# A change to a kernel

A Trainium2 kernel in Tile. Each change is traced through the code before it is run; then its result is given, and at the end why.

## The inputs

From the reference program:

~~~python
D_MODEL = 1024
BATCH = 1
SEQ = 128
DEPTH = 1
DEC_BATCH = 1
DEC_SEQ = 1024
PAST_LEN = 128
GRID_W = 64
HEAD_DIM = 64
N_HEADS = 4
ATTN_W = N_HEADS * 2 * HEAD_DIM
LRU_W = D_MODEL // 4
LRU_BLOCKS = 4
LRU_BW = LRU_W // LRU_BLOCKS
CONV_W = 4
FOURIER_W = D_MODEL // 4
FOURIER_GROUPS = 4
FOURIER_GW = FOURIER_W // FOURIER_GROUPS
MIX_W = ATTN_W + LRU_W + FOURIER_W
IN_W = 3 * ATTN_W + 2 * LRU_W + FOURIER_W
FFN_HIDDEN = -(-8 * D_MODEL // (3 * 256)) * 256
ROPE_BASE = 10000.0
RG_C = 8.0
Q_BLOCK = 128
EPS = 1e-6
kernel_name = "hybrid_diff_lru_fourier_prefix_dit_step"
_drawn_inputs = setup_inputs
def setup_inputs(seed: int = 0) -> dict:
    key = jax.random.key(seed)
    ks = jax.random.split(key, 26)
    f32 = jnp.float32
    D = D_MODEL
    def nrm(k, shape, s=1.0):
        return jax.random.normal(k, shape, f32) * s
    a_c = jax.random.uniform(ks[23], (DEPTH, 2, LRU_W), f32, minval=0.9, maxval=0.999)
    s = a_c ** (1.0 / RG_C)
    lru_lambda = jnp.log(s) - jnp.log1p(-s)
    return {
        'x_prompt': nrm(ks[0], (BATCH, SEQ, D)),
        'x_sample': nrm(ks[1], (DEC_BATCH, DEC_SEQ, D)),
        'cache_k': nrm(ks[2], (DEC_BATCH, DEPTH, PAST_LEN, N_HEADS, 2, HEAD_DIM)),
        'cache_v': nrm(ks[3], (DEC_BATCH, DEPTH, PAST_LEN, N_HEADS, 2 * HEAD_DIM)),
        'state_lru': nrm(ks[4], (DEC_BATCH, DEPTH, 2, LRU_W), 0.5),
        'c': nrm(ks[5], (DEC_BATCH, D)),
        'c_ctx': nrm(ks[6], (D,)),
        'w_mod': nrm(ks[7], (DEPTH, D, 6 * D), 0.5 * D ** -0.5),
        'b_mod': nrm(ks[8], (DEPTH, 6 * D), 0.01),
        'g_pre_mix': 1.0 + nrm(ks[9], (DEPTH, D), 0.05),
        'g_post_mix': 1.0 + nrm(ks[10], (DEPTH, D), 0.05),
        'g_pre_ffn': 1.0 + nrm(ks[11], (DEPTH, D), 0.05),
        'g_post_ffn': 1.0 + nrm(ks[12], (DEPTH, D), 0.05),
        'w_in': nrm(ks[13], (DEPTH, D, IN_W), D ** -0.5),
        'w_out': nrm(ks[14], (DEPTH, MIX_W, D), MIX_W ** -0.5),
        'w_lambda': nrm(ks[15], (DEPTH, 4, HEAD_DIM), 0.1),
        'g_subln': 1.0 + nrm(ks[16], (DEPTH, 2 * HEAD_DIM), 0.05),
        'conv_w': nrm(ks[17], (DEPTH, CONV_W, LRU_W), CONV_W ** -0.5),
        'conv_b': nrm(ks[18], (DEPTH, LRU_W), 0.01),
        'lru_wa': nrm(ks[19], (DEPTH, 2, LRU_BLOCKS, LRU_BW, LRU_BW), LRU_BW ** -0.5),
        'lru_ba': nrm(ks[20], (DEPTH, 2, LRU_W), 0.01),
        'lru_wx': nrm(ks[21], (DEPTH, 2, LRU_BLOCKS, LRU_BW, LRU_BW), LRU_BW ** -0.5),
        'lru_bx': nrm(ks[22], (DEPTH, 2, LRU_W), 0.01),
        'lru_lambda': lru_lambda,
        'w_gate_up': nrm(ks[24], (DEPTH, D, 2 * FFN_HIDDEN), D ** -0.5),
        'w_down': nrm(ks[25], (DEPTH, FFN_HIDDEN, D), FFN_HIDDEN ** -0.5),
    }
def setup_inputs(seed=0):
    import zlib
    import numpy as np
    out = dict(_drawn_inputs(seed))
    spreads = {}
    factors = {'cache_k': 6.989,
     'cache_v': 5.817,
     'state_lru': 4.466,
     'g_post_mix': 3.618,
     'g_pre_ffn': 2.936,
     'g_post_ffn': 4.088,
     'w_lambda': 2.893,
     'g_subln': 6.435,
     'lru_ba': 46.308,
     'lru_bx': 8.0}
    for name, (base, spread) in spreads.items():
        noise = np.random.default_rng([zlib.crc32(name.encode()), seed]).standard_normal(out[name].shape)
        drawn = base * np.exp(spread * noise) if base else spread * noise
        out[name] = __import__('jax').numpy.asarray(drawn.astype(out[name].dtype))
    for name, factor in factors.items():
        out[name] = (out[name] * factor).astype(out[name].dtype)
    return out
~~~

## The kernel

This version passes the check below. Parts that the changes do not touch are left out, as marked.

~~~python
import math
from collections import deque
import numpy as np
import concourse.bass as bass
import concourse.tile as tile
from concourse import mybir
F32 = mybir.dt.float32
F32R = mybir.dt.float32r
AF = mybir.ActivationFunctionType
OP = mybir.AluOpType
AX = mybir.AxisListType
PSUM = bass.MemoryType.PSUM
P = 128
D = 1024
NL = 1024
NP = 128
T = NL + NP
NT = T // P
KT = D // P
CW = 384
# ... lines 21 to 26 stand in the diff
RG_C = 8.0
GAP = 3
TL = NL + GAP + NP
LCH = TL // 3
UNITS = [("xf", 0, 0), ("xf", 1, 0), ("k", 0, 0), ("k", 0, 1), ("k", 1, 0), ("k", 1, 1),
         ("q", 0, 0), ("q", 0, 1), ("xr", 0, 0), ("gr", 0, 0), ("xr", 1, 0), ("gr", 1, 0),
         ("q", 1, 0), ("q", 1, 1)]
_BASE = {"xr": 1536, "gr": 1792, "xf": 2048}
NU = len(UNITS)
_V = {}
# ... lines 37 to 43 left out
def _tables():
# ... lines 45 to 50 left out
    t["dft_l"] = dl.reshape(4, 2, P, 256).transpose(2, 0, 1, 3)
# ... lines 52 to 54 left out
    for b in range(2):
        s = slice(b * 64, b * 64 + 64)
# ... lines 57 to 69 left out
    ang = (rc[:, None, :] * inv[None, :, None]).astype(f32).reshape(32, NL)
# ... lines 71 to 74 left out
def _layout(inp):
# ... lines 76 to 79 left out
    cols = []
    for kind, u, p in UNITS:
        if kind in _BASE:
            cols.append(_BASE[kind] + u * P + r)
        else:
            cols.append((512 if kind == "k" else 0) + (4 * u + r % 4) * 64
                        + r // 64 * 32 + p * 16 + r // 4 % 16)
    w = a["w_in"][0]
    wu = w[:, np.concatenate(cols)].reshape(KT, P, 14, P).transpose(2, 1, 0, 3)
    o["w_in_u"] = wu.reshape(14, P, D)
# ... lines 90 to 97 stand in the diff
    o["w_mod1"] = wm[:, 2048:]
    col = lambda v: v.reshape(-1, P).T
    vec = [col(a["b_mod"][0]), col(a["g_pre_mix"][0]), col(a["g_post_mix"][0]),
           col(a["g_pre_ffn"][0]), col(a["g_post_ffn"][0]), col(a["g_subln"][0]),
           a["conv_w"][0].reshape(4, 2, P).transpose(2, 1, 0).reshape(P, 8),
           col(a["conv_b"][0]), col(a["lru_ba"][0]), col(a["lru_bx"][0]),
           col(a["lru_lambda"][0]), col(a["state_lru"][0, 0]),
           np.stack([a["c"][0].reshape(KT, P), a["c_ctx"].reshape(KT, P)], 2)
           .transpose(1, 0, 2).reshape(P, 16)]
    o["vec"] = np.concatenate(vec, 1)
    bd = np.zeros((P, 2, 2, 2, P), np.float32)
    for gi, n in enumerate(("lru_wa", "lru_wx")):
        for u in range(2):
            for b in range(2):
                s = slice(b * 64, b * 64 + 64)
                bd[s, :, gi, u, s] = a[n][0, :, 2 * u + b].transpose(1, 0, 2)
    o["lru_w"] = bd
    ck = a["cache_k"][0, 0].reshape(P, 8, 2, 2, 16).transpose(3, 2, 4, 1, 0).reshape(64, 8, P)
    o["cache_kt"] = np.concatenate([ck, ck], 0)
    o["cache_v"] = a["cache_v"][0, 0].reshape(P, 512)
    o["w_lambda"] = a["w_lambda"][0].reshape(1, 256)
# ... lines 119 to 132 left out
_OUTS = {"y": (T, D), "new_k": (P, 512), "new_v": (P, 512), "new_h": (2, 256)}
def _body(tc, nc, A):
    PE, ACT, DVE, POOL, SP = nc.tensor, nc.scalar, nc.vector, nc.gpsimd, nc.sync
    def pool(name, bufs=1, side="left", space=None, **kw):
        if space is not None:
            kw["space"] = space
        return tc.alloc_tile_pool(name=name, bufs=bufs, side=side, **kw)
    def rdma(eng, out, in_):
        f = lambda v: v.bitcast(F32) if v.dtype == F32R else v
        eng.dma_start(f(out), f(in_))
    def copy(eng, out, in_):
        if eng is ACT:
            ACT.activation(out, in_, AF.Copy)
        else:
            eng.tensor_copy(out, in_)
    def lo(out, x, hi, eng=DVE):
        eng.tensor_tensor(out, x, hi.bitcast(F32), op=OP.subtract)
    def rstd(out, ssq, n, eps_ap=None):
        POOL.tensor_scalar(out, ssq, 1.0 / n, EPS if eps_ap is None else eps_ap,
                           op0=OP.mult, op1=OP.add)
        POOL.tensor_tensor(out, out, mhalf[:, :out.shape[1]], op=OP.pow)
    def mm3(out, wh, wl, xh, xl, first, last):
        PE.matmul(out, wh, xl, start=first, stop=False)
        PE.matmul(out, wh, xh, start=False, stop=False)
        PE.matmul(out, wl, xh, start=False, stop=last)
    QH, QL, KH, KL = [tc.dram_tile([512, NL], F32, name=n) for n in ("QH", "QL", "KH", "KL")]
    VS = tc.dram_tile([T, 512], F32, name="VS")
    QHP, QLP, KHP, KLP = [tc.dram_tile([64, 8, P], F32, name=n) for n in ("QHP", "QLP", "KHP", "KLP")]
    MH = tc.dram_tile([D, T], F32, name="MH")
# ... lines 162 to 167 stand in the diff
    vec = cp.tile([P, NV], F32, name="vec")
    ident = cp.tile([P, P], F32, name="ident")
    mhalf = cp.tile([P, 16], F32, name="mhalf")
    M = cp.tile([P, 2, 48], F32, name="M")
    S1 = cp.tile([P, 2, KT], F32, name="S1")
    S2 = cp.tile([P, 2, KT], F32, name="S2")
    nlam = cp.tile([P, 1], F32, name="nlam")
    gsub = cp.tile([P, 1], F32, name="gsub")
    V = {k: vec[:, s:e] for k, (s, e) in _V.items()}
# ... lines 177 to 189 left out
    def load_x(t):
        n, i = divmod(t, 3)
        if i == 0:
            xch[n] = st.tile([P, 3, D], F32, name=f"x{n}", tag="x", bufs=4)
        xts[t] = xch[n][:, i]
        SP.dma_start(xts[t], A["x"][t * P:(t + 1) * P])
    def load_raw(i):
        raws[i] = wp.tile([P, D], F32, name=f"raw{i}", tag="raw", bufs=2)
        SP.dma_start(raws[i], A["w_in_u"][i])
# ... lines 199 to 201 left out
    def split_lo(i):
        r = raws.pop(i).rearrange("p (k c) -> p k c", c=P)
        lo(wsl[i][:, 1], r, wsl[i][:, 0])
    def split_hi(i):
        w = wsl[i] = wp.tile([P, 2, KT, P], F32R, name=f"w{i}", tag="w", bufs=4)
        copy(ACT, w[:, 0], raws[i].rearrange("p (k c) -> p k c", c=P))
    def mod_mm(bank, w, k):
        n = w.shape[1] // 4
        for j in range(4):
            PE.matmul(bank[32 * j:32 * j + 32, :n], cm[:, k], w[:, n * j:n * j + n],
                      start=(k == 0), stop=(k == KT - 1), tile_position=(0, 32 * j))
    def mod_rows(bank, pl, name, w):
        rows = pl.tile([P, 512], F32, name=f"rows{name}", tag="rows", bufs=1)
        copy(DVE, rows[:, :w], bank[:, :w])
        return rows
    def mod_cols(rows, name, c0, w, tag):
# ... lines 218 to 222 left out
        cs = slice(c0 // P, c0 // P + 4 * nb)
        bm = V["b_mod"][:, cs].rearrange("p (j b) -> p j b", b=nb)
        for r in range(2):
            DVE.tensor_tensor(M[:, r, cs].rearrange("p (j b) -> p j b", b=nb),
                              bv[:, :, :, r], bm, op=OP.add)
    SP.dma_start(vec, A["vec"])
    SP.dma_start(ident, A["ident"])
    POOL.memset(mhalf, -0.5)
    zero = st.tile([P, P], F32, name="zero")
    DVE.memset(zero, 0.0)
    POOL.memset(cm, 0.0)
    ACT.activation(cm[:, :, 0:2], V["cond"].rearrange("p (k r) -> p k r", r=2), AF.Silu)
    wm = {}
    def load_wm0(s, q):
        t = wm[s, q] = st.tile([P, 2, 2, 256], F32, name=f"wm{s}{q}", tag="wm", bufs=6)
        SP.dma_start(t.rearrange("p k g c -> p (k g c)"),
                     A["w_mod0"][s, :, D * q:D * (q + 1)])
    ssx = st.tile([P, NT], F32, name="ssx")
    rsx = st.tile([P, NT], F32, name="rsx")
    junk = hh[:, KT - 1, 0:D]
    def square_x(t):
        c = slice(t, t + 1)
        ACT.activation(junk, xts[t], AF.Square, accum_out=ssx[:, c])
        rstd(rsx[:, c], ssx[:, c], D)
    def norm_x(t):
        DVE.tensor_scalar(xts[t], xts[t], rsx[:, t:t + 1], None, op0=OP.mult)
    psu = [[s0.tile([P, 512], F32, name=f"pu{u}{n}") for n in range(NCH)] for u in range(2)]
    turned = {}
    def turn_x(n, k0, k1, u, m):
        b = turned[n, k0] = psu[u][m]
        for i in range(3):
            for k in range(k0, k1):
                PE.transpose(b[:, i * P:(i + 1) * P],
                             xts[3 * n + i][:, k * P:(k + 1) * P], ident)
    def take_x(n, k0, k1, eng):
        if n not in xT:
            xT[n] = st.tile([P, KT, CW], F32, name=f"xT{n}", tag="x", bufs=4)
        copy((DVE, ACT)[eng], xT[n][:, k0], turned[n, k0][:, :CW])
    us = {}
    def modulate(n, k):
        u = us[n, k] = st.tile([P, CW], F32, name=f"u{n}_{k}", tag="u", bufs=3)
        c0 = n * CW
        for a, b, r in ([(0, CW, 0)] if n < 2 else [(0, 256, 0), (256, CW, 1)]):
# ... lines 266 to 268 left out
            DVE.tensor_scalar(u[:, a:b], x, s, h, op0=OP.mult, op1=OP.add)
    def rest(n, k, eng):
        c = slice(n * CW, (n + 1) * CW)
        lo(hl[:, k, c], us.pop((n, k)), hh[:, k, c], (DVE, POOL)[eng])
    rows0 = {}
    def mod0_mm(s):
        bank = aux(f"mod0{s}", "a")
        for k in range(KT):
            w = wm.pop((s, k // 2)) if k % 2 else wm[s, k // 2]
            for j in range(4):
                PE.matmul(bank[32 * j:32 * j + 32, :P], cm[:, k],
# ... lines 280 to 282 left out
        copy(DVE, rows0[s], bank[:, :P])
    def mod0_cols(s):
        bt = aux(f"modt0{s}", "b")
        PE.transpose(bt[:, :P], rows0.pop(s), ident)
        ks = slice(2 * s, 2 * s + 2)
        v = lambda x: x.rearrange("p (g k) -> p g k", g=2)[:, :, ks]
        bv = bt[:, :P].rearrange("p (g j q) -> p g j q", g=2, j=2)
        for r in range(2):
            DVE.tensor_tensor(v(M[:, r, 0:16]), bv[:, :, :, r], v(V["b_mod"][:, 0:16]), op=OP.add)
            DVE.scalar_tensor_tensor(S1[:, r, ks], M[:, r, 8 + 2 * s:10 + 2 * s], 1.0,
                                     V["g_pre_mix"][:, ks], op0=OP.add, op1=OP.mult)
    def unit_step(n, k):
        for u in range(2):
            mm3(psu[u][n][:, :CW], wsl[u][:, 0, k], wsl[u][:, 1, k],
                hh[:, k, n * CW:(n + 1) * CW], hl[:, k, n * CW:(n + 1) * CW],
                k == 0, k == KT - 1)
    def warm(n):
        b = aux(f"warm{len(warmed)}", "b")
        warmed.append(b)
        for _ in range(n):
            PE.matmul(b[:, :P], zero, zero, start=True, stop=True)
    wl = st.tile([P, 4, 64], F32, name="wl")
    def load_lambda():
        src = A["w_lambda"]
        SP.dma_start(wl.rearrange("p a b -> p (a b)"),
                     bass.AP(tensor=src.tensor, offset=src.offset, ap=[[0, P], [1, 256]]))
    warmed = []
    issue = {"D": warm, "E": load_lambda, "X": load_x, "M": load_wm0, "L": load_raw, "Q": square_x, "N": norm_x, "T": turn_x,
             "C": take_x, "A": mod0_mm, "B": mod0_cols, "W": split_hi, "V": split_lo,
# ... lines 312 to 314 left out
    def mod_gen(mb):
        w = {}
        def load(i):
            s, k = divmod(i, KT)
            w[i] = mb.tile([P, D], F32, name=f"wmb{i}", tag="wmb", bufs=3)
            SP.dma_start(w[i], A["w_mod1"][k * P:(k + 1) * P, s * D:(s + 1) * D])
        for i in range(2):
            load(i)
        for _ in range(7):
            yield
        for s in range(4):
            bank = aux(f"modb{s}", "b")
            for k in range(KT):
# ... lines 328 to 330 left out
                mod_mm(bank, w.pop(i), k)
                yield
            rows = mod_rows(bank, mb, f"b{s}", 256)
            yield
            mod_cols(rows, f"b{s}", 2048 + s * D, 256, "b")
            yield
        for r in range(2):
            DVE.scalar_tensor_tensor(S2[:, r], M[:, r, 32:40], 1.0, V["g_pre_ffn"],
                                     op0=OP.add, op1=OP.mult)
        DVE.tensor_scalar(S2, S2, math.sqrt(D), None, op0=OP.mult)
        gt = mb.tile([P, 2, 2, KT], F32, name="gt")
        for g, (kk, n) in enumerate(((16, "g_post_mix"), (40, "g_post_ffn"))):
            for r in range(2):
                DVE.scalar_tensor_tensor(gt[:, g, r], M[:, r, kk:kk + 8], math.sqrt(D), V[n],
                                         op0=OP.mult, op1=OP.mult)
        yield
        bt = aux("gtt", "b")
        PE.transpose(bt[0:32, 0:P], gt.rearrange("p g r k -> p (g r k)"), ident)
        gs = mb.tile([32, P], F32, name="gs")
        copy(DVE, gs, bt[0:32, 0:P])
# ... lines 351 to 353 left out
    def store_mix(stage, k, src, parts=3, full=None):
        w = T // parts
        for q in range(parts):
            c = slice(q * w, (q + 1) * w)
            if full is None:
# ... lines 359 to 362 left out
            copy(ACT, mh, src[:, c])
            yield
            lo(ml, src[:, c], mh)
# ... lines 366 to 370 left out
    def fft_gen(f):
        ld = {}
        for n, shp in (("dft_g", [P, 2, P]), ("dft_p", [P, 2, P]), ("alt_row", [1, 256]),
                       ("alt_col", [P, 2]), ("dft_l", [P, 4, 2, 256])):
            ld[n] = f.tile(shp, F32, name=n)
            SP.dma_start(ld[n], A[n])
        dg, dp, dl = ld["dft_g"], ld["dft_p"], ld["dft_l"]
        for _ in range(5):
            yield
        g = f.tile([P, 4, 2, 256], F32, name="fg")
# ... lines 381 to 546 left out
    def rope_gen(f, isk, u, a, b):
# ... lines 548 to 562 left out
        for p_, (m, o, op) in enumerate(((a, b, OP.subtract), (b, a, OP.add))):
            for c0, c1 in ((0, HT), (HT, T)):
# ... lines 565 to 579 left out
                for (dst, dstp), t_ in ((dh, yh), (dl, yl)):
                    d4 = dst.rearrange("(u h q r) t -> u q r h t", u=2, h=4, q=2)[u, p_]
                    if e < w:
                        dp = dstp.rearrange("(q r) (u h) t -> u q r h t", u=2, q=2)[u, p_]
# ... lines 584 to 586 left out
    class Queue:
        def __init__(self, wait):
            self.wait, self.ready, self.items = wait, 0.0, deque()
        def step(self):
# ... lines 591 to 612 left out
    P_ = {}
    def evac(i, ps):
        kind, u, p = UNITS[i]
        src = ps[:, :, :CW]
        if kind == "xf":
            copy(DVE if u else ACT, xft[u].rearrange("p (n c) -> p n c", c=CW), src)
        elif kind == "xr":
            if u == 0:
# ... lines 621 to 625 left out
                rs = P_["res"] = pool("res", side="right")
# ... lines 627 to 662 left out
    DVE.tensor_reduce(dt, pr, axis=AX.X, op=OP.add)
    ACT.activation(dt, dt, AF.Exp)
    DVE.tensor_tensor(nlam, dt[:, 1:2], dt[:, 0:1], op=OP.subtract)
    DVE.tensor_scalar(nlam, nlam, LI, None, op0=OP.subtract)
# ... lines 667 to 683 left out
            r = wp.tile([P, 4, 256], F32, name=f"vr{half}{q}", tag="raw", bufs=2)
# ... lines 685 to 709 left out
        for half, src in ((0, KH), (1, KL)):
# ... lines 711 to 721 left out
        for half, (s0, s1) in ((0, (QH, QL)), (1, (QL, QH))):
# ... lines 723 to 739 left out
    def v_tile(half, t, b):
        cs = slice(256 * half, 256 * half + 256)
# ... lines 742 to 751 left out
                  wp.tile([P, D], F32, name=f"vs{t}", tag="raw", bufs=2)[:, :256])
# ... lines 753 to 773 left out
        for _ in range(n):
# ... lines 775 to 807 left out
        DVE.tensor_reduce(nm, s, axis=AX.XY, op=OP.max, negate=True)
# ... lines 809 to 831 left out
    def tgroup(n, g, eng, extra=None):
# ... lines 833 to 855 left out
    def osquare(n):
        d = U[n]
        o = d["o"]
        jk = aw.tile([P, P], F32, name=f"jk{n}", tag="jk", bufs=1)
        so = aw.tile([P, 1], F32, name=f"so{n}", tag="so", bufs=4)
        ACT.activation(jk, o, AF.Square, accum_out=so)
# ... lines 862 to 866 left out
        POOL.tensor_scalar(e0, s0, EPS, s0, op0=OP.mult, op1=OP.mult)
# ... lines 868 to 899 left out
        for k0, k1 in ks:
# ... lines 901 to 909 left out
        SP.dma_start(dst, bass.AP(tensor=s.tensor, offset=s.offset, ap=[[0, P], [1, D]]))
# ... lines 911 to 918 left out
    def rstd2(v):
        POOL.tensor_scalar(v[:, 0:1], v[:, 0:1], v[:, 1:2], D * EPS, op0=OP.add, op1=OP.add)
        POOL.tensor_tensor(v[:, 0:1], v[:, 0:1], mhalf[:, 0:1], op=OP.pow)
# ... lines 922 to 924 left out
            otm[t] = mo.tile([P, 2, 512], F32, name=f"tm{t}", tag="tm", bufs=2)
        ACT.activation(otm[t][:, n], opsum[t][n], AF.Square, accum_out=ovec[:, t, n:n + 1])
    def oproj_post1(t):
        o, tm, v = opsum.pop(t), otm[t], ovec[:, t]
# ... lines 929 to 936 left out
        (SP if t < NT - 1 else ACT).dma_start(X1[t * P:(t + 1) * P], xt[t])
        rstd2(v[:, 2:4])
    def oproj_post2(t):
        tm, v = otm[t], ovec[:, t]
        x = xt[t].rearrange("p (n c) -> p n c", c=512)
        for n in range(2):
            DVE.tensor_scalar(tm[:, n], x[:, n], v[:, 2:3], None, op0=OP.mult)
    opsum = {}
    def op_gen():
        for t in range(NT):
            opsum[t] = [op[t % 2].tile([P, 512], F32, name=f"op{t}{n}", tag=f"op{n}")
                        for n in range(2)]
            for ki, _ in enumerate(oproj_mm(t, opsum[t])):
# ... lines 950 to 956 left out
    def prompt_gen():
# ... lines 958 to 964 left out
        for half, ss in ((0, (KHP, QHP, QLP)), (1, (KLP, QLP, QHP))):
            for dst, src in zip((kp, *qp), ss):
                rdma(SP, g8(dst)[64 * half:64 * half + 64], src)
# ... lines 968 to 981 left out
        DVE.tensor_reduce(nm, s, axis=AX.X, op=OP.max, negate=True)
        e = big("ep", "p0")
        for i in range(2):
            yield
            for g in range(4 * i, 4 * i + 4):
                ACT.activation(g8(e)[:, g], s[:, g], AF.Exp, bias=nm[:, g:g + 1],
                               accum_out=ss[:, g:g + 1])
        s0, s1 = ss[:, 0:8:2], ss[:, 1:8:2]
        DVE.reciprocal(c, s1)
        DVE.scalar_tensor_tensor(c, c, nlam, s0, op0=OP.mult, op1=OP.mult)
        w, o = big("wtp", "wt"), big("op", "wt")
        hd = lambda x, h: x[:, h * P:(h + 1) * P]
        for h in range(NH):
            DVE.scalar_tensor_tensor(hd(w, h), g8(e)[:, 2 * h + 1], c[:, h:h + 1], g8(e)[:, 2 * h],
                                     op0=OP.mult, op1=OP.add)
        yield
        b = aux_free("tpp")
        for h in range(NH):
            PE.transpose(hd(b, h), hd(w, h), ident)
        copy(DVE, o[:, 512:1024], b)
        yield
        b = aux_free("opp")
        for h in range(NH):
            PE.matmul(hd(b, h), hd(o, 4 + h), hd(vp, h) if h < 2 else hd(vst[:, 7], h - 2),
                      start=True, stop=True)
        for h in range(NH):
            ACT.activation(o[:, 1024:], hd(b, h), AF.Square, accum_out=so[:, h:h + 1])
        DVE.scalar_tensor_tensor(c, s0, EPS, s0, op0=OP.mult, op1=OP.mult)
        DVE.scalar_tensor_tensor(so, so, 1.0 / P, c, op0=OP.mult, op1=OP.add)
        POOL.tensor_tensor(so, so, mhalf[:, :NH], op=OP.pow)
        yield
        for h in range(NH):
            DVE.tensor_scalar(hd(o, 4 + h), hd(b, h), so[:, h:h + 1], None, op0=OP.mult)
        yield
        b = aux_free("onp")
        for h in range(NH):
            PE.transpose(hd(b, h), hd(o, 4 + h), ident)
        for i in range(2):
# ... lines 1020 to 1023 left out
            DVE.scalar_tensor_tensor(ml, x, gsub, mh.bitcast(F32), op0=OP.mult, op1=OP.subtract)
# ... lines 1025 to 1030 left out
    def play(ops):
        for x in ops.split():
            if x[0] == "v":
                v_steps(int(x[1:]))
            elif x[0] == "p":
# ... lines 1036 to 1040 left out
    before, after_ = PRE.split("r")
# ... lines 1042 to 1048 left out
    for n in range(N + 7):
        a, t_, v, c = n, n - 3, n - 4, n - 6
        if n == LEAD:
# ... lines 1052 to 1056 left out
            woh = wo.tile([P, KT, D], F32R, name="woh")
            wol = wo.tile([P, KT, D], F32R, name="wol")
# ... lines 1059 to 1061 left out
            G1 = mx.tile([P, D], F32, name="G1")
            ovec = mx.tile([P, NT, 4], F32, name="ovec")
# ... lines 1064 to 1107 left out
        if has(n - 1):
            coef(n - 1)
            if not on_dve:
                weights(n - 1, POOL)
# ... lines 1112 to 1118 left out
        elif has(c):
# ... lines 1120 to 1139 left out
        if has(a) and units[a][1] == 6 and units[a][0] + 1 < NH:
            cache_lo(units[a][0] + 1)
    tp.release()
    al.release()
    aw.release()
    kv.release()
    PT, NS0, NS, HK, HK0, KO2, HQ = (5, 4), 4, 7, (7, 7), (2, 3), 5, 1
    CN = [64 * n for n in PT]
    CO = [0, CN[0]]
    VIS = [(g, (0,)) for g in range(3)]
    for g in range(3, NJ):
        VIS.append((g, (0, 1)))
        if g in (6, 10, 14):
            VIS.append((g // 4 - 1, (1,)))
    NV_ = len(VIS)
    ring = pool("ring", side="right")
    raw = [ring.tile([P, 2, D], F32, name="raw_gu0")]
    t2, t3 = [ring.tile([P, 512], F32, name=n) for n in ("t2", "t3")]
    slots = [ring.tile([P, 2, 512], F32R, name=f"gu{i}") for i in range(NS0)]
    mo = pool("mo", side="right")
    avp = pool("av", side="right", reuse_waits="tile")
    AV = [[avp.tile([P, 7, 4, CN[0]], F32R, name=f"av0{h}") for h in range(2)]]
    def load_gu(v):
        SP.dma_start(raw[v % 2].rearrange("p a c -> p (a c)"), A["w_gu"][VIS[v][0]])
    PRODS = (0, 3, 1, 4, 6, 2, 5)
    def weight_sums(v):
        r = raw[v % 2]
        POOL.tensor_tensor(t3, r[:, 1, 512:], r[:, 1, :512], op=OP.subtract)
        POOL.tensor_tensor(t2, t3, r[:, 0, :512], op=OP.add)
        POOL.tensor_tensor(r[:, 1, :512], r[:, 1, :512], r[:, 0, :512], op=OP.subtract)
    def prep(q):
        v, p = divmod(q, 7)
        if v >= NV_:
            return
        r = raw[v % 2]
        if q == 0:
            weight_sums(0)
        b11, b21, b12, b22 = r[:, 0, :512], r[:, 0, 512:], r[:, 1, :512], r[:, 1, 512:]
        src = (b11, t2, b21, t3, b12, b21, b22)[p]
        w = slots[q % NS]
        copy(ACT, w[:, 0], src)
        lo(w[:, 1], src, w[:, 0])
        if p == 2:
            POOL.tensor_tensor(b21, b21, t2, op=OP.subtract)
        elif p == 5 and v + 1 < NV_:
            weight_sums(v + 1)
        elif p == 6 and v + 2 < NV_:
            load_gu(v + 2)
    def token_split(dst, u, i, vs, src):
        c = slice(64 * i, 64 * i + 64)
        copy(ACT, dst[0][:, vs, :, c], src)
        lo(dst[1][:, vs, :, c], src, dst[0][:, vs, :, c])
    def token_operands1(dst, u, i):
        token_split(dst, u, i, slice(0, 2), u[:, 0:4:2])
        token_split(dst, u, i, slice(2, 3), u[:, 3:4])
    def token_sums(u):
        a11, a21, a12, a22 = [u[:, j] for j in range(4)]
        POOL.tensor_tensor(a22, a21, a22, op=OP.add)
        POOL.tensor_tensor(a21, a11, a21, op=OP.subtract)
        POOL.tensor_tensor(a11, a22, a11, op=OP.subtract)
        POOL.tensor_tensor(a12, a12, a11, op=OP.subtract)
    def token_operands2(dst, u, i):
        token_split(dst, u, i, slice(3, 7), u)
    hu, hb = {}, {}
    def h2_turn(t, q):
        tm = otm[t].rearrange("p n c -> p (n c)")
        hb[t, q] = b = dn.tile([P, 512], F32, name=f"ot{t}{q}", tag="dn")
        for i in range(4):
            k = 4 * q + i
            PE.transpose(b[:, i * P:(i + 1) * P], tm[:, k * P:(k + 1) * P], ident)
    def h2_mod(t, q):
        r = 0 if t < 8 else 1
        if q == 0:
            hu[t] = mo.tile([P, 4, 4, 64], F32, name=f"ou{t}", tag="ou", bufs=2)
        u, b = hu[t], hb.pop((t, q))
        for i in range(4):
# ... lines 1216 to 1220 left out
            else:
                DVE.tensor_scalar(o, x, S2[:, r, k:k + 1], M[:, r, 24 + k:25 + k],
                                  op0=OP.mult, op1=OP.add)
# ... lines 1224 to 1228 left out
    rstd2(ovec[:, 0])
# ... lines 1230 to 1233 left out
    for t, ki in opg:
        if ki == 6 and t + 2 < NT:
# ... lines 1236 to 1250 left out
        if ki == 7:
            oproj_sq(t, 1)
            rstd2(ovec[:, t])
# ... lines 1254 to 1266 left out
            if t + 2 < NT:
# ... lines 1268 to 1277 left out
    slots += [sl.tile([P, 2, 512], F32R, name=f"gu{i}") for i in range(NS0, NS)]
    raw.append(sl.tile([P, 2, D], F32, name="raw_gu1"))
    load_gu(1)
    fp = pool("ffn", reuse_waits="tile")
    AV.append([fp.tile([P, 7, 4, CN[1]], F32R, name=f"av1{h}") for h in range(2)])
    LEADQ = 4
    gb, nbank, banks = None, 0, [0, 1, 2, 3]
    def bank(name):
        nonlocal nbank
        i = banks[nbank % len(banks)]
        nbank += 1
        pl, tag = (ga, f"g{i}") if i < 4 else (gb, f"g{i}") if i < 6 else (dn, "dn")
        return pl.tile([P, 512], F32, name=name, tag=tag)
    def product(q, c):
        a, w = PRODS[q % 7], slots[q % NS]
        ah, al_ = AV[c]
        n = CN[c]
        b = bank(f"g{q}_{c}")[:, :n]
        for k in range(4):
            ks = slice(k * P, (k + 1) * P)
            mm3(b, w[:, 0, ks], w[:, 1, ks], ah[:, a, k, :n], al_[:, a, k, :n], k == 0, k == 3)
        return b
    TMP = {}
    def after(q, cs, bs):
        v, p = divmod(q, 7)
        c0, c1 = CO[cs[0]], CO[cs[-1]] + CN[cs[-1]]
        flat = lambda x: x.rearrange("p (t c) -> p t c", c=64)
        def tile_(tag, w, bufs):
            if TMP.get(tag, (None,))[0] != v:
                TMP[tag] = v, fp.tile([P, w], F32, name=f"{tag}{v}", tag=tag, bufs=bufs)
            return TMP[tag][1]
        def tmp(tag, a=c0, b=c1):
            return flat(tile_(tag, CO[1] + CN[1], 1)[:, a:b])
        def half(h, a=c0, b=c1):
            return (tile_("hf", 2 * (CO[1] + CN[1]), 2)[:, 2 * a:2 * b]
                    .rearrange("p (t h c) -> p t h c", h=2, c=64)[:, :, h])
        for c, b in zip(cs, bs):
            w = CO[c], CO[c] + CN[c]
            b = flat(b)
            add = lambda out, x: DVE.tensor_tensor(out, b, x, op=OP.add)
            if p == 0:
                copy(ACT, tmp("s1", *w), b)
            elif p == 1:
                add(tmp("u2", *w), tmp("s1", *w))
            elif p == 2:
                add(half(0, *w), tmp("s1", *w))
            elif p == 3:
                add(tmp("u3", *w), tmp("u2", *w))
            elif p == 4:
                add(half(1, *w), tmp("u3", *w))
                add(tmp("u2", *w), tmp("u2", *w))
            elif p == 5:
                add(tmp("u3", *w), tmp("u3", *w))
            else:
                add(tmp("u2", *w), tmp("u2", *w))
        if p == 2:
            ACT.activation(half(0), half(0), AF.Silu)
        elif p == 5:
            ACT.activation(tmp("u3"), tmp("u3"), AF.Silu)
            POOL.tensor_tensor(half(1), half(1), tmp("u3"), op=OP.mult)
        elif p == 6:
            DVE.tensor_tensor(half(0), half(0), tmp("u2"), op=OP.mult)
            SP.dma_start(HB[2 * c0 // P:2 * c1 // P, :, VIS[v][0]].rearrange("t p c -> p t c"),
                         TMP["hf"][1][:, 2 * c0:2 * c1].rearrange("p (t c) -> p t c", c=P))
    def second_chunk():
        def staged(t):
            u = hu[t] = mo.tile([P, 4, 4, 64], F32, name=f"ub{t}", tag="tm", bufs=2)
            SP.dma_start(u.rearrange("p a k c -> p (a k c)"), H2B[t - PT[0]])
        staged(5)
        for t in (7, 5, 8, 6):
            token_operands1(AV[1], hu[t], t - PT[0])
            token_sums(hu[t])
            yield
            yield
            yield
            token_operands2(AV[1], hu[t], t - PT[0])
            yield
# ... lines 1355 to 1395 stand in the diff
                    prep(nprep)
                    nprep += 1
                if q == 4:
                    op[0].release()
                    gb = pool("gb", space=PSUM, reuse_waits="tile")
                    banks += [4, 5]
                bs = [product(q, c) for c in c_]
                if q in (H8, H8 + 1):
                    h2_turn(8, q - H8)
                    h2_mod(8, q - H8)
                if q == 13:
                    banks += [6, 7]
# ... lines 1408 to 1493 stand in the diff
    dq.release()
    sl.release()
    gb.release()
    dn.release()
    ga.release()
    cp.release()
def kernel(**inputs):
    import concourse.bacc as _bacc
    from concourse.bass_utils import run_bass_kernel_spmd as _run
    arrays = _layout(inputs)
    nc = _bacc.Bacc("TRN2", target_bir_lowering=False, num_devices=1)
    A = {}
    for n, a in arrays.items():
        A[n] = nc.dram_tensor("in_" + n, a.shape, mybir.dt.from_np(a.dtype), kind="ExternalInput").ap()
    for n, s in _OUTS.items():
        A[n] = nc.dram_tensor("out_" + n, s, F32, kind="ExternalOutput").ap()
    with tile.TileContext(nc) as tc:
        with tc.manual_schedule():
            _body(tc, nc, A)
    r = _run(nc, [{"in_" + n: a for n, a in arrays.items()}], core_ids=[0]).results[0]
    y = r["out_y"]
    return (y[NL:].reshape(1, NP, D), y[:NL].reshape(1, NL, D),
            r["out_new_k"].reshape(1, 1, NP, NH, 2, 64), r["out_new_v"].reshape(1, 1, NP, NH, 128),
            r["out_new_h"].reshape(1, 1, 2, 256))
~~~

## The check

Each version is built for the chip and then run in the instruction-level simulator with its race detector on. The run must end, and the outputs must be finite and agree with the reference within bounds. A version can fail by a data race, a semaphore race, a deadlock, NaN or inf, wrong values, a read of memory that it has not written, or a refusal by the build. The simulator fills memory that was never written with NaN and refuses most reads of bytes that still belong to an earlier tile. Tile gives a tile its slot at its first write; tiles of one tag take their slots in the order in which the code first writes them, while other ready work may be reordered; a deadlock over slots is found when the kernel is built. The race detector takes semaphore waits and drains, with what follows from them, as order. Queue order serves between TensorE's matmuls and transposes, except in the row-tile case below; on another engine it does not order a compute instruction's write after an earlier compute instruction's read, whatever the distance. It also counts as data races, when nothing orders them, two engines on one PSUM bank and 32-partition quadrant, reads included; two matmuls from different row tiles of one tiling mode into one bank and quadrant; and two Pool instructions in which different Q7 cores both read or both write the same 16 partitions, the cores being counted from each operand's start partition. A wait on an engine's compute instruction covers its earlier compute instructions. Most reads of SBUF or PSUM bytes last written under another tensor's name are refused, padding included.

## Change 1, to the kernel above

~~~diff
--- before.py
+++ after.py
@@ -21,6 +21,7 @@
 NCH = T // CW
 HID = 2816
 NJ = HID // P
+NK = NJ // 2
 NH = 4
 EPS = 1e-6
 LI = 0.8 - 0.6 * math.exp(-0.3 * 0)
@@ -90,8 +91,8 @@
     o["w_in_v"] = w[:, 1024:1536].reshape(KT, P, 2, 256).transpose(2, 1, 0, 3).reshape(2, P, 2 * D)
     g = a["w_gate_up"][0].reshape(KT, P, 2, NJ, P).transpose(3, 2, 1, 0, 4)
     o["w_gu"] = g.reshape(NJ, 2, P, D).transpose(0, 2, 1, 3).reshape(NJ, P, 2 * D)
-    o["w_down"] = (a["w_down"][0].reshape(NJ // 2, 2, P, 2, 512).transpose(0, 3, 2, 1, 4)
-                   .reshape(NJ, P, D))
+    o["w_down"] = (a["w_down"][0].reshape(2, NK, P, 2, 512).transpose(1, 2, 0, 3, 4)
+                   .reshape(NK, P, 4 * 512))
     o["w_out"] = a["w_out"][0]
     wm = a["w_mod"][0]
     o["w_mod0"] = wm[:, :2048].reshape(KT, P, 2, 4, 256).transpose(3, 1, 0, 2, 4).reshape(4, P, 4 * D)
@@ -162,6 +163,8 @@
     ML = tc.dram_tile([D, T], F32, name="ML")
     X1 = tc.dram_tile([T, D], F32, name="X1")
     HB = tc.dram_tile([NT, P, NJ, P], F32, name="HB")
+    HS = [tc.dram_tile([8, P, NK, P], F32, name=f"HS{i}") for i in range(2)]
+    WT = tc.dram_tile([NK, P, 4 * 512], F32, name="WT")
     H2B = tc.dram_tile([2, P, D], F32, name="H2B")
     GR = tc.dram_tile([2, 16, P], F32, name="GR")
     cp = pool("const")
@@ -1355,41 +1358,100 @@
             yield
             if t == 5:
                 staged(6)
+    def down_weight_sums(j, step):
+        if step == 0:
+            TW[:] = [mo.tile([P, 2, 512], F32, name=f"tw{j}{i}", tag="tm", bufs=2) for i in range(2)]
+            for i in range(2):
+                SP.dma_start(TW[i].rearrange("p a c -> p (a c)"), A["w_down"][j, :, D * i:D * i + D])
+            return
+        b11, b12, b21, b22 = [TW[i][:, k] for i in range(2) for k in range(2)]
+        if step == 1:
+            POOL.tensor_tensor(b22, b22, b12, op=OP.subtract)
+            POOL.tensor_tensor(b12, b12, b11, op=OP.subtract)
+        else:
+            POOL.tensor_tensor(b11, b11, b22, op=OP.add)
+            POOL.tensor_tensor(b21, b21, b11, op=OP.subtract)
+            for i in range(2):
+                SP.dma_start(WT[j, :, D * i:D * i + D], TW[i].rearrange("p a c -> p (a c)"))
+    def hidden_sums(j, step):
+        if step == 0:
+            SA[:] = [mo.tile([P, 8, P], F32, name=f"sa{j}{i}", tag="ou", bufs=2) for i in range(2)]
+            SP.dma_start(SA[0], HB[0:8, :, j].rearrange("t p c -> p t c"))
+            return
+        pair = lambda x: x[:, :8 * P].rearrange("p (r e c) -> p r e c", e=2, c=P)
+        flat = lambda x: x.rearrange("p t c -> p (t c)")
+        (a11, a21), (a12, a22) = [[pair(x)[:, :, e] for e in range(2)]
+                                  for x in (flat(SA[0]), TMP_H[0])]
+        s1, s4 = [SA[1][:, 4 * i:4 * i + 4] for i in range(2)]
+        if step == 1:
+            POOL.tensor_tensor(s1, a21, a22, op=OP.add)
+            POOL.tensor_tensor(a21, a11, a21, op=OP.subtract)
+        else:
+            POOL.tensor_tensor(a11, s1, a11, op=OP.subtract)
+            POOL.tensor_tensor(s4, a12, a11, op=OP.subtract)
+            for i in range(2):
+                SP.dma_start(HS[i][:, :, j].rearrange("t p c -> p t c"), SA[i])
+    TW, SA, TMP_H = [], [], [None]
+    WSRC = ((0, 0), (1, 0), (0, 2), (1, 3), (1, 1), (1, 2), (0, 3))
+    NDP = len(WSRC)
+    def hsrc(p, r):
+        k0, k1 = slice(0, NK), slice(NK, NJ)
+        if r == 4:
+            return HB[8, :, k0 if p in (0, 4) else k1]
+        return (HB[2 * r, :, k0], HS[0][2 * r], HB[2 * r, :, k1], HS[0][2 * r + 1], HS[1][r],
+                HB[2 * r + 1, :, k1], HS[1][4 + r])[p]
+    runs = []
+    for p in range(NDP):
+        rs = list(range(4))
+        if p % 2 == 0:
+            rs = [4] + rs if p == 6 else rs + [4]
+        runs += [(p, r) for r in rs]
+    NR = len(runs)
     dw, dstage = [], {}
+    NLD = (NK + 1) // 2
     def load_d(i):
-        if i < NJ:
-            r = (raw[1][:, 0], raw[1][:, 1], raw[0][:, 0])[i % 3]
-            n, j = divmod(i, NJ // 2)
-            dstage[i] = r
-            SP.dma_start(r, A["w_down"][2 * j + n])
+        if i < NDP * NLD:
+            p, li = divmod(i, NLD)
+            m = min(2, NK - 2 * li)
+            r = dstage[i] = (raw[1][:, 0], raw[1][:, 1], raw[0][:, 0], raw[0][:, 1])[i % 4]
+            src, c = WSRC[p]
+            SP.dma_start(r[:, :512 * m].rearrange("p (j c) -> p j c", c=512),
+                         (WT if src else A["w_down"])[2 * li:2 * li + m, :, 512 * c:512 * c + 512]
+                         .rearrange("j p c -> p j c"))
     def split_d(i):
-        if i < 2 * NJ:
-            r, w = dstage[i // 2][:, i % 2 * 512:i % 2 * 512 + 512], dw[i % len(dw)]
+        p, j = divmod(i, NK)
+        if p < NDP:
+            li = NLD * p + j // 2
+            r, w = dstage[li][:, j % 2 * 512:j % 2 * 512 + 512], dw[i % (2 * NK)]
             copy(ACT, w[:, 0], r)
             lo(w[:, 1], r, w[:, 0])
-            if i % 2:
-                load_d(i // 2 + 3)
+            if j % 2 or j == NK - 1:
+                load_d(li + 4)
     hid, hraw = {}, {}
-    def load_h(t, i):
-        r = hraw[t, i] = dp.tile([P, NJ // 2, P], F32, name=f"hr{t}{i}{len(hid)}", tag="hr", bufs=2)
-        SP.dma_start(r, HB[t, :, NJ // 2 * i:NJ // 2 * (i + 1)])
-    def split_h(t, i):
-        h = hid[t, i] = dp.tile([P, 2, NJ // 2, P], F32R, name=f"hd{t}{i}{len(hid)}", tag="hd", bufs=4)
-        r = hraw.pop((t, i))
-        copy(ACT, h[:, 0], r)
-        lo(h[:, 1], r, h[:, 0])
+    def load_h(k):
+        if k < NR:
+            r = hraw[k] = dp.tile([P, NK, P], F32, name=f"hr{k}", tag="hr", bufs=2)
+            SP.dma_start(r, hsrc(*runs[k]))
+    def split_h(k):
+        if k < NR:
+            h = hid[k] = dp.tile([P, 2, NK, P], F32R, name=f"hd{k}", tag="hd", bufs=3)
+            r = hraw.pop(k)
+            copy(ACT, h[:, 0], r)
+            lo(h[:, 1], r, h[:, 0])
     nprep = NS0
     extra = second_chunk()
     H8 = 4
+    sums_d, sums_h = 0, None
     for v, (g, cs) in enumerate(VIS):
         last = v == NV_ - 1
+        whole = len(cs) == 2
         for c_ in ([(c,) for c in cs] if last else [cs]):
             if last and c_ == (1,):
                 avp.release()
                 dp = pool("dp", side="right", reuse_waits="tile")
-                load_h(0, 0)
-                G2 = [dp.tile([P, D], F32, name="G2"), raw[0][:, 1]]
-                fv = dp.tile([P, NT, 2], F32, name="fv")
+                load_h(0)
+                load_h(1)
+                dw += [dp.tile([P, 2, 512], F32R, name=f"dw{i}") for i in range(2, 8)] + slots
             for p in range(7):
                 q = 7 * v + p
                 while nprep <= q + LEADQ:
@@ -1408,86 +1470,131 @@
                 after(q, c_, bs)
                 if extra is not None and next(extra, 1):
                     extra = None
+                if sums_h is not None and p in (2, 3) and not (last and c_ == (1,)):
+                    hidden_sums(sums_h, p - 1)
+                    if p == 3:
+                        sums_h = None
+                if whole and not last and v >= 3 and sums_d < NK and p in (0, 4, 5):
+                    down_weight_sums(sums_d, max(p - 3, 0))
+                    sums_d += p == 5
+                if g >= NK and whole and p == 5 and (not last or c_ == (1,)):
+                    hidden_sums(g - NK, 0)
+                if g >= NK and whole and p == 6 and (not last or c_ == (1,)):
+                    sums_h, TMP_H[0] = g - NK, TMP["hf"][1]
                 if v == NV_ - 2 and p == 3:
                     load_d(0)
                     load_d(1)
                 if last and c_ == (0,):
                     if p == 0:
-                        dw += [mo.tile([P, 2, 512], F32R, name=f"dw{i}", tag="tm" if i < 2 else "ou",
-                                       bufs=2) for i in range(4)] + slots
+                        dw += [mo.tile([P, 2, 512], F32R, name=f"dw{i}", tag="tm", bufs=2)
+                               for i in range(2)]
                     if p == 3:
                         load_d(2)
-                    if 1 <= p <= 4:
-                        split_d(p - 1)
+                        load_d(3)
+                    if p in (2, 4):
+                        split_d(p // 2 - 1)
                 elif last:
-                    if p == 1:
-                        load_h(0, 1)
-                    if p == 4:
-                        split_h(0, 0)
-                    if p > 0:
-                        split_d(p + 3)
+                    split_d(p + 2)
+                    if p == 3:
+                        split_h(0)
         if v == 2:
             assert extra is None
+    assert sums_d == NK and sums_h == NK - 1
+    hidden_sums(sums_h, 1)
+    hidden_sums(sums_h, 2)
     fp.release()
     dq = pool("dq", reuse_waits="tile")
-    dw += [dq.tile([P, 2, 512], F32R, name=f"dw{i}") for i in range(len(dw), 24)]
-    fg = [dq.tile([P, 512], F32, name=f"fg{t}") for t in range(NT)]
+    acc = {(r, n): dq.tile([P, 512], F32, name=f"acc{r}{n}") for r in range(4) for n in range(4)}
+    dw += [dq.tile([P, 2, 512], F32R, name=f"dw{i}") for i in range(15, 20)]
+    dw += [mo.tile([P, 2, 512], F32R, name=f"dw{i}", tag="ou", bufs=2) for i in (20, 21)]
+    G2 = [dq.tile([P, D], F32, name=f"G2{r}") for r in range(2)]
+    fv = dq.tile([P, NT, 2], F32, name="fv")
+    jk = dp.tile([P, 512], F32, name="fj")
+    acc[4, 0], acc[4, 1] = t2, t3
     xr = {}
     def load_x1(t):
-        xr[t] = dp.tile([P, D], F32, name=f"xr{t}", tag="xr", bufs=2)
+        xr[t] = dq.tile([P, D], F32, name=f"xr{t}", tag="xr", bufs=2)
         SP.dma_start(xr[t], X1[t * P:(t + 1) * P])
-    def post(t, n, b):
-        gt = G2[0 if t < 8 else 1][:, 512 * n:512 * n + 512]
-        ACT.activation(t2, b, AF.Square, accum_out=fv[:, t, n:n + 1])
-        f = t3 if n else fg[t]
-        DVE.tensor_tensor(f, b, gt, op=OP.mult)
-        if n:
-            rstd2(fv[:, t])
-            x = xr[t].rearrange("p (n c) -> p n c", c=512)
-            for i, y in enumerate((fg[t], t3)):
-                DVE.scalar_tensor_tensor(x[:, i], y, fv[:, t, 0:1], x[:, i], op0=OP.mult, op1=OP.add)
-                if t == 0:
-                    SP.dma_start(A["y"][t * P:(t + 1) * P, 512 * i:512 * i + 512], x[:, i])
-            if t > 0:
-                SP.dma_start(A["y"][t * P:(t + 1) * P], xr[t])
-    runs = [(0, t) for t in range(NT)] + [(1, t) for t in reversed(range(NT))]
+    def norm_half(t, n, a, eng=DVE):
+        ACT.activation(jk, a, AF.Square, accum_out=fv[:, t, n:n + 1])
+        eng.tensor_tensor(a, a, G2[0 if t < 8 else 1][:, 512 * n:512 * n + 512], op=OP.mult)
+    def out_tile(t, a0, a1):
+        rstd2(fv[:, t])
+        x = xr[t].rearrange("p (n c) -> p n c", c=512)
+        for i, y in enumerate((a0, a1)):
+            DVE.scalar_tensor_tensor(x[:, i], y, fv[:, t, 0:1], x[:, i], op0=OP.mult, op1=OP.add)
+            if t == 6:
+                SP.dma_start(A["y"][t * P:(t + 1) * P, 512 * i:512 * i + 512], x[:, i])
+        if t != 6:
+            SP.dma_start(A["y"][t * P:(t + 1) * P], xr[t])
+    def down_after(p, r, b):
+        def add(out, x):
+            DVE.tensor_tensor(out, b, x, op=OP.add)
+        if r == 4:
+            x, y = acc[4, 0], acc[4, 1]
+            if p == 0:
+                copy(ACT, x, b)
+            elif p == 2:
+                add(y, x)
+                norm_half(8, 0, y, POOL)
+            elif p == 4:
+                add(x, x)
+            else:
+                add(x, x)
+                norm_half(8, 1, x)
+                out_tile(8, y, x)
+            return
+        c11, c12, c21, c22 = [acc[r, n] for n in range(4)]
+        if p == 0:
+            copy(ACT, c11, b)
+        elif p == 1:
+            add(c12, c11)
+        elif p == 2:
+            add(c11, c11)
+            norm_half(2 * r, 0, c11, POOL)
+        elif p == 3:
+            add(c21, c12)
+        elif p == 4:
+            add(c22, c21)
+            add(c12, c12)
+            norm_half(2 * r + 1, 1, c22, POOL)
+        elif p == 5:
+            add(c21, c21)
+            norm_half(2 * r + 1, 0, c21)
+            out_tile(2 * r + 1, c21, c22)
+        else:
+            add(c12, c12)
+            norm_half(2 * r, 1, c12)
+            out_tile(2 * r, c11, c12)
     done = None
-    for i, (n, t) in enumerate(runs):
-        nxt = None
-        if n == 0 and t + 1 < NT:
-            nxt = t + 1
-        elif n == 1 and 0 < t < NT - 1:
-            nxt = t - 1
-        b = bank(f"d{n}_{t}")
-        for j in range(NJ):
-            if i == 0 and j + 10 < NJ:
-                split_d(j + 10)
-            if j == 0:
-                if nxt is not None and i:
-                    load_h(nxt, 0)
-                    load_h(nxt, 1)
-                if n:
-                    load_x1(t)
-            if i == 0 and j == 2:
-                split_h(0, 1)
-            if i == 0 and j in (6, 8):
-                load_h(nxt, int(j > 6))
-            if i == 0 and j == 11:
+    ndw = 9
+    for k, (p, r) in enumerate(runs):
+        b = bank(f"d{p}_{r}")
+        for j in range(NK):
+            if k == 0 and j < 2:
+                split_d(ndw)
+                ndw += 1
+            if j == 1:
+                if done is not None:
+                    down_after(*done)
+                if k > 0:
+                    load_h(k + 1)
+            if j == (5 if k else 7):
+                split_h(k + 1)
+            if k == 0 and j == 9:
                 grow(G2[0], 1, 0)
                 grow(G2[1], 1, 1)
-            if nxt is not None and j in ((14, 18) if i == 0 else (8, 14)):
-                split_h(nxt, int(j > 8 if i else j > 14))
-            if j == 1 and done is not None:
-                post(*done)
-            if (n, t) == (0, 7) and j in (16, 18):
-                split_d(NJ + (j - 16) // 2)
-            h = hid[t, j // 11]
-            w = dw[(NJ * n + j) % len(dw)]
-            mm3(b, h[:, 0, j % 11], h[:, 1, j % 11], w[:, 0], w[:, 1], j == 0, j == NJ - 1)
-            if (n, t) == (0, NT - 1) and j > 0:
-                split_d(NJ + 2 + j - 1)
-        done = t, n, b
-    post(*done)
+            if j == 6 and (p == 5 or p == 6):
+                load_x1((2 * r + 1 if p == 5 else 2 * r) if r < 4 else 8)
+            if (11 * k + j) % 3 == 2 and (k or j > 7) and ndw < NK * (p + 2):
+                split_d(ndw)
+                ndw += 1
+            w = dw[(NK * p + j) % (2 * NK)]
+            h = hid[k]
+            mm3(b, h[:, 0, j], h[:, 1, j], w[:, 0], w[:, 1], j == 0, j == NK - 1)
+        done = p, r, b
+    assert ndw >= NK * NDP
+    down_after(*done)
     dp.release()
     mo.release()
     ring.release()
~~~

### Trace

1. The hunks, in order.
 - `NK = NJ // 2` = 11.
 - `w_down` is re-laid as [11, P, 2048], in the order (k half, n half, c).
 - New DRAM tiles `HS[0]`, `HS[1]` [8,P,11,P] and `WT` [11,P,2048].
 - `down_weight_sums` uses pool `mo` tag "tm". `hidden_sums` uses `mo` tag "ou", `HB`, `HS` and the "hf" tile.
 - `WSRC`, `hsrc`, `runs`, `load_d`, `split_d`, `load_h`, `split_h` are new or rewritten, with tags "hr" (2) and "hd" (3).
 - The visit loop gains calls to the sums. The `dw` slots are laid out anew, 22 in all.
 - The tail has `acc`, `norm_half`, `out_tile`, `down_after` and a loop over 31 runs.

2. Weight algebra. `TW[0]` holds b11, b12 and `TW[1]` holds b21, b22. Step 1 gives b22 = B22-B12 and b12 = B12-B11. Step 2 gives b11 = B11+B22-B12 = T2 and b21 = B21-T2. `WT` columns 0..3 are therefore T2, T1, -T4, T3. `WSRC` gives B11, T2, B21, T3, T1, -T4, B22 for p = 0..6.

3. Hidden algebra. `s1` = A21+A22, a21 = A11-A21 = S3, a11 = S1-A11 = S2, `s4` = A12-S2. `hsrc` gives A11, S2, A12, S3, S1, A22, S4, which pairs with step 2. In `down_after`, c11 = M1+M2, c12 = M1+M6+M5+M3, c21 = M1+M6+M7-A22·T4, c22 = M1+M6+M7+M5. These are the Winograd results. Does row tile 8 work, given that p = 4 carries T1 and not B12? x = A·(B12-B11) + A·B11 = A·B12, so yes.

4. Space. `avp` held 2·7·4·320·4 = 71680 bytes. `dp` holds hr 2·5632 = 11264, hd 3·11264 = 33792, six dw 24576 and `fj` 2048, a sum of 71680. That is equal, so it fits in the same room. `fp` held 57344 + 6912 + 9216 = 73472. `dq` holds acc 32768, dw 20480, G2 8192, xr 8192 and fv 72 before padding, in all about 69.7 thousand bytes, which is smaller. In `mo`, "tm" and "ou" tiles stay 4096 bytes.

5. `dw` count: 2 ("tm") + 6 + 7 `slots` = 15, then 5 (15..19), then 2 ("ou"), giving 22 = 2·NK. In the last visit, `split_d(p + 2)` at p = 6 writes dw[8] = `slots[0]`. The last reader of that slot is product p = 0 of chunk 1, emitted six products before, and Tile's tracking orders the write behind it.

6. Staging. `load_d(0)` and `load_d(1)` at visit 23, p = 3 take `raw[1]`. By then `prep` has reached 7·23+7, so the seven operands of visit 23 are all made from `raw[1]`. `load_d(2)` and `load_d(3)` at the last visit, p = 3 take `raw[0]`, after prep of p = 6 of visit 24 (lead 4). Closed.

7. "tm" rotation: `down_weight_sums` starts at v = 3, and `assert extra is None` at v = 2 shows the `ub` tiles are done. Eleven whole visits are needed and 18 exist before the last, so `sums_d` reaches 11. `dw0` and `dw1` come later.

8. The "hf" tile: `TMP_H[0]` is taken at p = 6 of its visit and read at p = 2, 3 of the next visit. With `bufs=2`, the tile of the visit after that reuses the slot, behind those reads. In the last visit both chunks share one tile, since `TMP` is keyed by v. Closed.

9. Now the other input, `SP.dma_start(SA[0], HB[0:8, :, j]...)`, issued at p = 5 of every whole visit with g >= 11, j = g - 11. Are all eight token tiles of hidden column j written by then? `HB` is written by `after` at p = 6: `HB[2 * c0 // P:2 * c1 // P, :, VIS[v][0]]`. Chunk 0 has c0 = 0, c1 = 320, which is tiles 0..4. Chunk 1 has 320..576, tiles 5..8. For g >= 3 both chunks are written in one visit. For g = 0, 1, 2 the first visits are `(g, (0,))`, so tiles 5..8 wait for the late visits.

10. Late visits: `if g in (6, 10, 14): VIS.append((g // 4 - 1, (1,)))`. g = 6 gives 0, g = 10 gives 1, g = 14 gives 2. The order is 0,1,2 (chunk 0), 3..6, then (0,(1,)), 7..10, then (1,(1,)), 11, 12, 13, 14, then (2,(1,)), 15..21. This is 25 visits, and the diff does not alter the list.
 - g = 11, j = 0: column 0, chunk 1 was written after g = 6. Good.
 - g = 12, j = 1: written after g = 10. Good.
 - g = 13, j = 2: read at p = 5 of g = 13, while tiles 5, 6, 7 of column 2 are written only after all of g = 14.
 - g = 14, j = 3 and on: written in whole visits. Good.

11. Could something hold the read back? Tile draws a dependency on accesses traced before, and the write of `HB[5:9, :, 2]` is traced two visits after the read. It can only become a write after that read. No other printed line writes `HB`, and the old code read `HB` only in the tail and from the last visit on. So `SA[0][:, 5:8]` takes three tiles of DRAM that nothing wrote, on every schedule. `hidden_sums(2, 1)` and `(2, 2)` then read them: a21 for row tiles 5 and 7, a11 for 6. The result goes to `HS` and would spoil products 1, 3, 4 and 6 of the down projection.

12. Remaining places, briefly. `hidden_sums` engines: Pool on SBUF tiles only, legal. `norm_half(..., POOL)` works on `acc` and `G2`, both SBUF. `add` on DVE has one PSUM input. `mm3` into a [P,512] fp32 tile is one bank. `load_h(k + 1)` then `split_h(k + 1)` match, and "hd" with 3 slots covers k and k+1. `ndw` starts at 9, after indices 0..8 are split.

13. Weighing: the algebra, slots and space close. The one fault is the early read of `HB[5:8, :, 2]` at g = 13. The simulator's NaN fill is what lies there, so the first symptom is expected as a read of unwritten memory at that DMA; NaN downstream is the same fault seen later. The forecast is a failure by an unwritten read.

Verdict before the run: it reads memory that it has not written, or goes out of bounds (chance of passing: 4 in 100).

### Result

The version produced NaN or inf.

~~~text
NonfiniteError: HB_71 has 49152 nan elements, 37.5%
~~~

## Trying a fix

Steps 9 to 11 found this fault. The 49152 NaN elements are 3·128·128, tiles 5, 6 and 7 of `HB` column 2, and 37.5% is three of the eight tiles in `HB[0:8, :, j]`. The visit `(2, (1,))` must come before g = 13.

~~~diff
--- before.py
+++ after.py
@@ -1153,5 +1153,5 @@
     for g in range(3, NJ):
         VIS.append((g, (0, 1)))
-        if g in (6, 10, 14):
+        if g in (6, 10, 12):
             VIS.append((g // 4 - 1, (1,)))
     NV_ = len(VIS)
~~~

With `g // 4 - 1` still 2 for g = 12, `(2, (1,))` now stands between g = 12 and g = 13. Its p = 6 write precedes the read at p = 5 of g = 13, and columns 0 and 1 stay in time. The count stays 25 and the last visits keep their parity. The sums of g = 12 now run during a one-chunk visit, as those of g = 14 did, with two "hf" slots. The remaining risk is a hidden fault or a value error in the new tail. Chance of passing: 84 in 100.

The patched version passed the check.

The pass confirms that the early read was the only fault the check met; it does not prove each tail hunk alone, and the patched version was not run on a chip. The patch cures the fault: `(2, (1,))` is moved ahead of the read, so the read now depends on its write, and no part of the change is given up. Moving column 2's `hidden_sums` steps behind its late visit instead would not do alone: they also read the "hf" tile of g = 13, and by then `TMP_H[0]` is the tile of g = 14, so column 13 would have to be kept or loaded again from `HB`.

## Why change 1 failed

A load from DRAM can depend only on writes traced before it, so every visit that fills part of a column must stand in `VIS` ahead of the load. Before the change, printed reads of `HB` began with `load_h` in the last visit, behind every late visit.

The order is wrong in the program itself. A chip would load whatever DRAM held and spoil the operands built from `HS` (not run). The code decides this; the NaN fill is only how the simulator shows it.

The trace in hindsight. The forecast of a failure, and its place, were right; the verdict named a read of unwritten memory, while the run reported it as NaN or inf. Steps 9 to 11 decided it: they list the visits and place the read ahead of the write. Step 13 expected the report at that DMA, and the message fits.

Step 1 is false in "31 runs". Each of the four even p has five entries and each of the three odd p has four, so `NR` is 20 + 12 = 32. Nothing rested on that number.

The message settles only the early read. The pass of the patched version supports, in the simulator, the closings on algebra, slots and space. The trace named no second fault.

To carry over. When a change moves a consumer of a staged DRAM buffer from after the producing loop into it, list the visit order and check for each column that every slice read is written by code that comes before the read, above all where some visits write only part of a column.
